# A change to a kernel

A Trainium2 kernel in raw Bass. Each change is traced through the code before it is run; then its result is given, and at the end why.

## The inputs

From the reference program:

~~~python
D_MODEL = 2048
BATCH = 1
SEQ = 256
DEPTH = 1
EPS = 1e-6
ROPE_THETA = 10000.0
Q_BLOCK = 128
MLA_HEADS = 8
MLA_Q_RANK = 768
MLA_KV_RANK = 512
MLA_NOPE = 128
MLA_ROPE = 64
MLA_V = 128
MLA_QK = MLA_NOPE + MLA_ROPE
DIFF_HEADS = 8
DIFF_HD = 64
DIFF_VD = 2 * DIFF_HD
PEER_HEADS = 8
PEER_NKEYS = 128
PEER_EXPERTS = PEER_NKEYS * PEER_NKEYS
PEER_QDIM = 256
PEER_HALF = PEER_QDIM // 2
PEER_TOPK = 16
PEER_CHUNK = 128
OFF_CQ = 0
OFF_CKV = OFF_CQ + MLA_Q_RANK
OFF_KR = OFF_CKV + MLA_KV_RANK
OFF_DQ = OFF_KR + MLA_ROPE
OFF_DK = OFF_DQ + DIFF_HEADS * 2 * DIFF_HD
OFF_DV = OFF_DK + DIFF_HEADS * 2 * DIFF_HD
OFF_GATE = OFF_DV + DIFF_HEADS * DIFF_VD
IN_COLS = OFF_GATE + 2 * D_MODEL
DEPTH_2 = 2
RET_HEADS = 4
RET_HEAD_DIM = D_MODEL // 2 // RET_HEADS
RET_WIDTH = RET_HEADS * RET_HEAD_DIM
CONV_WIDTH = D_MODEL - RET_WIDTH
CONV_K = 3
RET_CHUNK = 128
EVEN_IN = 4 * RET_WIDTH + 4 * CONV_WIDTH
ATTN_HEAD_DIM = 64
ATTN_Q_HEADS = D_MODEL // ATTN_HEAD_DIM
WINDOW = 128
def setup_inputs(seed=0):
    out = dict(first_inputs(seed))
    for name, value in second_inputs(seed + 1).items():
        if name != "x":
            out[name + "_2"] = value
    return out
def setup_inputs(seed=0):
    import zlib
    import numpy as np
    out = dict(_drawn_inputs(seed))
    spreads = {}
    factors = {'b_gate': 4.206,
     'g_cq': 5.305,
     'g_ckv': 3.95,
     'od_norm_w_2': 8.0,
     'od_q_norm_w_2': 8.0,
     'od_k_norm_w_2': 8.0,
     'od_sinks_2': 56.242}
    for name, (base, spread) in spreads.items():
        noise = np.random.default_rng([zlib.crc32(name.encode()), seed]).standard_normal(out[name].shape)
        drawn = base * np.exp(spread * noise) if base else spread * noise
        out[name] = __import__('jax').numpy.asarray(drawn.astype(out[name].dtype))
    for name, factor in factors.items():
        out[name] = (out[name] * factor).astype(out[name].dtype)
    return out
~~~

## The kernel

This version passes the check below. Parts that the changes do not touch are left out, as marked.

~~~python
from contextlib import ExitStack
import concourse.bass as bass
from concourse import mybir
import numpy as np
P = 128
T = 256
D = 2048
F32, F32R, U32 = mybir.dt.float32, mybir.dt.float32r, mybir.dt.uint32
ALU, ACT, AX = mybir.AluOpType, mybir.ActivationFunctionType, mybir.AxisListType
EPS = 1e-6
RAW_SLOTS = 4
SPLIT_SLOTS = 2
# ... lines 13 to 15 left out
H = 8
NOPE, ROPE, VD = 128, 64, 128
# ... lines 18 to 33 left out
GEMMS = {"w_narrow": (1, 8), "w_att": (8, 8), "w_gate": (8, 8), "w_uq": (3, 3), "w_ukv": (4, 2), "w_oa": (4, 4),
# ... lines 35 to 40 left out
def route_slot(g, step):
    if g == 0:
        return 17 + step
    return 51 + ROUTE_NEXT * (g - 1) + step * (ROUTE_NEXT - 2) // ROUTE_PAIR
# ... lines 45 to 50 left out
QP_BANKS = [(0, 1, 6, 7), (2, 3, 4, 5)]
# ... lines 52 to 58 left out
for _name, _ in STREAM:
# ... lines 60 to 67 left out
def build(nc, a, out, x2_dram, gates_dram):
    with ExitStack() as ctx:
        def sb(name, cols, dt=F32):
            return ctx.enter_context(nc.sbuf_tensor(name, [P, cols], dt))
        def sem(name):
            return ctx.enter_context(nc.semaphore(name))
# ... lines 74 to 87 left out
        ident = sb("ident", P)
# ... lines 89 to 99 left out
        sums = sb("sums", 16)
        rsum = sb("rsum", 16)
        lam = sb("lam", 4)
# ... lines 103 to 121 left out
        DD = at(26.5, 2, 3072)
# ... lines 123 to 126 left out
        O_D = DD[:, :, 0:1024]
        SQ_D = at(94.5, 2, 1024)
        O1 = at(115.5, 2, 1024)
# ... lines 130 to 139 left out
        S_D = [at(82.5 + 1.625 * k, 386) for k in range(3)]
        PT_D = [at(87.5 + 1.5 * k, 384) for k in range(2)]
# ... lines 142 to 147 left out
        REP = at(17, 2, P)
        QPT = at(50.5, 16, T)
# ... lines 150 to 204 left out
        O3 = at(98, 2, D)
        JUNK3 = at(52, 2, W)
        bank = [ctx.enter_context(nc.psum_tensor(f"bank{b}", [P, 512], F32)) for b in range(8)]
# ... lines 208 to 218 left out
        turned = sem("turned")
# ... lines 220 to 225 left out
        norm_root = sem("norm_root")
        tm_ready = sem("tm_ready")
        region_free = sem("region_free")
        act_in = sem("act_in")
        act_out = sem("act_out")
        x2_saved = sem("x2_saved")
# ... lines 232 to 237 stand in the diff
        rstd_taken = sem("rstd_taken")
        low_out = sem("low_out")
        score_out = sem("score_out")
        zero_ready = sem("zero_ready")
        gates_zeroed = sem("gates_zeroed")
        routed = sem("routed")
# ... lines 244 to 267 left out
        def _(sp):
# ... lines 269 to 291 left out
            def load_x(q, part=0, parts=1):
                n = W // parts
                s = slice(q * W + part * n, q * W + part * n + n)
                sp.dma_start(X[:, :, s], a["x"].rearrange("(t p) d -> p t d", p=P)[:, :, s])\
                  .then_inc(x_in[4 if part else q], 16)
            def store(c):
                s = slice(c * W, c * W + W)
# ... lines 299 to 331 left out
        def _(gp):
# ... lines 333 to 339 left out
            load(ident[:, :], a["ident"], 0)
# ... lines 341 to 364 left out
            for h in range(H):
# ... lines 366 to 368 left out
                for t in range(2):
                    for k in range(TOPK):
                        c = t * P + h * TOPK + k
                        gp.indirect_dma_start(cells, bass.IndirectOffsetOnAxis(ap=place[:, c:c + 1], axis=0),
                                              picked[:, c:c + 1], None, compute_op=ALU.add).then_inc(scattered, 16)
            gp.wait_ge(scattered, 16 * 2 * TOPK * H)
# ... lines 375 to 394 left out
            row("k_norm", KN, 9)
            row("sinks", SINKS, 9)
            load(COS3, a["cos64"], 9)
            load(SIN3, a["sin64"], 9)
            load(BAND, a["band"], 9)
        SIDE_N = {0: 16, 1: 96, 2: 48, 3: 16, 4: 32, 5: 16, 6: 64, 7: 16, 9: 96, 10: 64}
# ... lines 401 to 419 stand in the diff
               dict(units=[diff_unit(u) for u in range(2 * H)], scale=DIFF_SCALE, mask=CAUSAL, S=S_D, PT=PT_D,
                    score_banks=(4,), turn_banks=(5,), value_banks=(6, 7)),
               dict(units=[swa_unit(h) for h in range(AH)], scale=None, mask=BAND, S=S_3, PT=PT_3,
                    score_banks=(4,), turn_banks=(5,), value_banks=(6,))]
        def values_at(A, u):
            return bank[A["value_banks"][u % len(A["value_banks"])]][:, 0:2 * A["units"][u]["vd"]]
        def seg(S, qb, sink):
            o, n = (0, 128) if qb == 0 else (129, 256)
            return S[:, o:o + n + (1 if sink else 0)]
        def cols(v, k):
            return [v[:, t, k * 128:k * 128 + 128] for t in range(2)]
        TURNS = {
# ... lines 432 to 437 left out
            "oa": [cols(O1, k) for k in range(8)],
            "ob": [cols(O_D, k) for k in range(8)],
# ... lines 440 to 449 left out
            "o3": [cols(O3, k) for k in range(16)],
# ... lines 451 to 455 left out
        def _(pe):
            turns = Count()
            ready = Count()
            def turn_pair(pair):
# ... lines 460 to 463 left out
                for k, tile in enumerate(pair):
                    for t in range(2):
                        mm = pe.transpose(dst[:, k * T + t * P:k * T + t * P + P], tile[t], ident[:, :])
                mm.then_inc(turned, 1)
            def gemm_chunk(name, c, i, body, width=W, beside=None, slot=0, first_wait=None, feed=None):
                _, nb = GEMMS[name]
# ... lines 470 to 474 left out
                for q in range(nb):
# ... lines 476 to 481 left out
                    for kk in range(2):
                        there = 2 * b + kk + 1 if i is None else i * (2 * body * nb) + (2 * b + kk + 1)
                        k = 2 * home(name, q) + kk
                        s = slice(kk * width, kk * width + width)
                        first, last = q == 0 and kk == 0, q == nb - 1 and kk == 1
# ... lines 487 to 490 left out
                        for t in range(2):
                            pe.matmul(acc[t], xh[t], h_[:, s], start=first, stop=False)
                            pe.matmul(acc[t], xl[t], h_[:, s], start=False, stop=False)
                        pe.wait_ge(lo_ready, there)
                        for t in range(2):
                            mm = pe.matmul(acc[t], xh[t], l_[:, s], start=False, stop=last)
                        if width == W:
                            mm.then_inc(block_used, 1)
                    if width < W:
                        mm.then_inc(block_used, 2)
                    if beside is not None:
                        beside(slot + q)
            def feeder(name, wait):
                todo = list(enumerate(pairs(name)))
# ... lines 505 to 532 left out
            def attention_steps(k):
                A, s = ATT[k], att[k]
                U = A["units"]
                def scores(u):
                    nb = len(A["score_banks"])
                    if u >= nb:
                        pe.wait_ge(s["masked"], u - nb + 1)
                    dst = bank[A["score_banks"][u % nb]]
                    qk = U[u]["qk"]
                    for o, q0, k0, n in ((0, 0, 0, 128), (128, 128, 0, 256)):
                        for j, (q, kk) in enumerate(qk):
                            mm = pe.matmul(dst[:, o:o + n], q[:, q0:q0 + 128], kk[:, k0:k0 + n], start=j == 0,
                                           stop=j == len(qk) - 1)
                    mm.then_inc(s["scores"], 1)
                def turn_probs(u):
                    pe.wait_ge(s["exp"], u + 1)
                    nb = len(A["turn_banks"])
                    if u >= nb:
                        pe.wait_ge(s["taken"], u - nb + 1)
                    dst = bank[A["turn_banks"][u % nb]]
                    S = A["S"][u % 3]
                    for j, o in enumerate((0, 129, 257)):
                        mm = pe.transpose(dst[:, j * P:j * P + P], S[:, o:o + 128], ident[:, :])
                    mm.then_inc(s["turned"], 1)
                def values(u):
                    pe.wait_ge(s["taken"], u + 1)
                    nb = len(A["value_banks"])
                    if u >= nb:
                        pe.wait_ge(s["out"], u - nb + 1)
                    pt, dst, vd, v = A["PT"][u % 2], values_at(A, u), U[u]["vd"], U[u]["v"]
                    pe.matmul(dst[:, 0:vd], pt[:, 0:128], v[0], start=True, stop=True)
                    pe.matmul(dst[:, vd:2 * vd], pt[:, 128:256], v[0], start=True, stop=False)
                    pe.matmul(dst[:, vd:2 * vd], pt[:, 256:384], v[1], start=False, stop=True).then_inc(s["pv"], 1)
                return scores, turn_probs, values
            def attention(k):
                scores, turn_probs, values = attention_steps(k)
                n = len(ATT[k]["units"])
                for step in range(n + 3):
                    if step == 2:
                        pe.wait_ge(chunk_out, FIRST_CHUNK["w_oa"])
                    if step < n:
                        scores(step)
                    if 2 <= step < n + 2:
                        turn_probs(step - 2)
                    if step >= 3:
                        values(step - 3)
                    if step in (5, 7, 9):
                        turn_oa(step // 2 - 2)
            def turn_oa(j):
                pe.wait_ge(att[0]["out"], 2 * j + 2)
# ... lines 583 to 585 left out
            pe.transpose(bank[6][:, 0:16], gain_rows[64:80, :], ident[64:80, 64:80]).then_inc(gains_turned, 1)
            def x_there(j):
                if j == 1:
                    pe.wait_ge(x_in[4], 16)
                elif j % 2 == 0:
                    pe.wait_ge(x_in[j // 2], 16)
            gemm_chunk("w_narrow", 0, None, 0, width=320, first_wait=turned_from(turns.n), feed=feeder("h1", x_there))
# ... lines 593 to 599 stand in the diff
                if 16 <= slot < 24:
# ... lines 601 to 614 stand in the diff
                    turn_pair(pairs("lat")[slot - 60])
            gemm("w_gate", tail=8, beside=beside_gate)
            first_lat = turns.n - 4
            turn_pair(pairs("lat")[4])
            def beside_ukv(slot):
                if slot == 5:
                    pe.wait_ge(tm_ready, ready.next())
                if slot >= 5:
                    turn_pair(pairs("ob")[slot - 5])
# ... lines 624 to 655 left out
            def qp_scores(c):
# ... lines 657 to 659 left out
                for t in range(2):
                    for j in range(4):
                        mm = pe.matmul(bank[QP_BANKS[c % 2][t]][:, j * P:j * P + P], QPT[:, 4 * c + j, t * P:t * P + P],
                                       KEYS[:, j % 2], start=True, stop=True)
                    mm.then_inc(score_mm, 1)
            def beside_qp(slot):
                if slot in (13, 21, 29, 37):
                    qp_scores(slot // 8 - 1)
                if slot == 13:
                    pe.wait_ge(tm_ready, ready.next())
                    for t in range(2):
                        mm = pe.transpose(bank[7][:, t * P:t * P + P], REP[:, t], ident[:, :])
                    mm.then_inc(rstd_turned, 1)
            first_h2 = turns.n - 6
            feed = late_feeder("h2", x2_there)
            def high_by_tokens(acc, h_, s, k, first):
                pe.matmul(acc[:, :], h_[:, s], xt[:, qp_tile(k)].rearrange("p w t -> p (w t)"), start=first, stop=False)
            def low_by_tokens(acc, l_, s, k, last):
                return pe.matmul(acc[:, 0:T], l_[:, s], xt_hi[:, qp_tile(k)], start=False, stop=last)
            for c in range(4):
                for q in range(8):
# ... lines 681 to 694 left out
                    for kk in range(2):
                        parts = [slice(kk * W + n * P, kk * W + n * P + P) for n in range(4)]
# ... lines 697 to 700 left out
                        for n in range(4):
                            mm = low_by_tokens(bank[QP_BANKS[c % 2][n]], l_, parts[n], 2 * q + kk, q == 7 and kk == 1)
                        mm.then_inc(block_used, 1)
                    beside_qp(8 * c + q)
            def expert_u(j, i):
# ... lines 706 to 710 left out
                for q in range(2):
                    b = FIRST["w_u"] + 2 * j + q
                    h_, l_ = hi[b % 2], lo[b % 2]
                    for half in range(2):
# ... lines 715 to 717 left out
                        for kk in tiles:
                            high_by_tokens(bank[6 + g % 2], h_, slice(kk * P, kk * P + P), 8 * q + kk, 8 * q + kk == 0)
                        pe.wait_ge(lo_ready, there if i is None else i * 8 + there)
                        for kk in tiles:
                            mm = low_by_tokens(bank[6 + g % 2], l_, slice(kk * P, kk * P + P), 8 * q + kk,
                                               8 * q + kk == 15)
                        mm.then_inc(block_used, 1)
# ... lines 725 to 731 left out
            def expert_v(j, i, first, last):
                for q in range(2):
# ... lines 734 to 739 left out
                    for n in range(2):
                        there = 2 * b + n + 1 if i is None else i * 8 + (2 * b + n + 1)
                        acc = [bank[4 * t + 2 * q + n][:, :] for t in range(2)]
                        s = slice(n * W, n * W + W)
                        pe.wait_ge(hi_ready, there)
                        if first and q == 1 and n == 0:
                            pe.wait_ge(added, N_EXPERT_TILES)
                        for t in range(2):
                            pe.matmul(acc[t], wh[t], h_[:, s], start=first, stop=False)
                            pe.matmul(acc[t], wl[t], h_[:, s], start=False, stop=False)
                        pe.wait_ge(lo_ready, there)
                        for t in range(2):
                            mm = pe.matmul(acc[t], wh[t], l_[:, s], start=False, stop=last)
                        mm.then_inc(block_used, 1)
# ... lines 754 to 764 left out
            def ret_scores(h):
# ... lines 766 to 769 left out
                for o, k0, q0, n in ((0, 0, 0, 256), (256, 128, 128, 128)):
                    for j in range(2):
                        mm = pe.matmul(bank[4 + h % 2][:, o:o + n], T2[:, 8 + 2 * h + j, k0:k0 + 128],
                                       T2[:, 2 * h + j, q0:q0 + n], start=j == 0, stop=j == 1)
                mm.then_inc(ret_mm, 1)
# ... lines 775 to 821 left out
            scores, turn_probs, values = attention_steps(2)
            qk_turns = Count()
            def turn_qk(pair):
# ... lines 825 to 827 left out
                for k, tile in enumerate(pair):
                    for t in range(2):
                        mm = pe.transpose(bank[7][:, k * T + t * P:k * T + t * P + P], tile[t], ident[:, :])
                mm.then_inc(qk_turned, 1)
            def beside_oin(slot):
# ... lines 833 to 836 left out
                g, part = divmod(slot - 16, 8)
# ... lines 838 to 842 left out
                if 0 <= u < AH:
                    if u % 8 == 0:
                        pe.wait_ge(qk_taken, 2 + 2 * (u // 8 + 1))
                    scores(u)
                if 0 <= u - 3 < AH:
                    turn_probs(u - 3)
                if 0 <= u - 5 < AH:
                    values(u - 5)
# ... lines 851 to 861 left out
        def _(act):
# ... lines 863 to 867 left out
            def done(ins):
                ins.then_inc(act_step, 1)
                act.wait_ge(act_step, steps.next())
            def split(b, i=None, per=0, width=BLOCK, parts=2):
# ... lines 872 to 878 left out
                for part in range(parts):
# ... lines 880 to 884 left out
                    c = slice(part * width // parts, (part + 1) * width // parts)
                    act.activation(hi[d][:, c], raw[s][:, c], ACT.Copy).then_inc(hi_ready, 2 // parts)
# ... lines 887 to 909 left out
            def gain_pair(name, g, j):
                n = turns.next()
                act.wait_ge(turned, n)
                for e in range(2):
                    k = 2 * home(name, j) + e
                    ins = act.activation(xt_hi[:, k], bank[4 + n % 2][:, e * T:e * T + T], ACT.Copy,
                                         scale=gain[:, g + 2 * j + e:g + 2 * j + e + 1])
                ins.then_inc(turn_hi, 1)
            def plain_pair(name, j):
                n = turns.next()
                act.wait_ge(turned, n)
                k = 2 * home(name, j)
                act.activation(xt_hi[:, k:k + 2], bank[4 + n % 2][:, :].rearrange("p (k t) -> p k t", t=T), ACT.Copy)\
# ... lines 923 to 948 left out
            def attention_steps(k):
                A, s = ATT[k], att[k]
                U = A["units"]
                def exp(u):
                    act.wait_ge(s["masked"], u + 1)
                    S = A["S"][u % 3]
                    for qb in range(2):
                        v = seg(S, qb, U[u]["sink"] is not None)
                        j = 2 * (u % 8) + qb
                        ins = act.activation(v, v, ACT.Exp, bias=nmax[:, j:j + 1], accum_out=sums[:, j:j + 1])
                    ins.then_inc(s["exp"], 1)
                def take(u):
                    act.wait_ge(s["turned"], u + 1)
                    if u >= 2:
                        act.wait_ge(s["pv"], u - 1)
                    src = bank[A["turn_banks"][u % len(A["turn_banks"])]]
                    act.activation(A["PT"][u % 2], src[:, 0:384], ACT.Copy).then_inc(s["taken"], 1)
                return exp, take
            def attention(k):
                exp, take = attention_steps(k)
                n = len(ATT[k]["units"])
                for step in range(n + 2):
                    if step < n:
                        exp(step)
                    if step >= 2:
                        take(step - 2)
                    if step in (6, 8):
                        plain_pair("w_oa", step // 2 - 3)
# ... lines 977 to 980 left out
            for k, g in enumerate(("g_norm2", "g_even", "g_odd", "g_final")):
# ... lines 982 to 984 left out
            done(act.activation(root[:, 0:1], eps[:, 0:1], ACT.Copy))
            split(0, width=640, parts=1)
            act.wait_ge(gains_ready, 1)
            def head_att(slot):
# ... lines 989 to 993 left out
                    else:
                        act.wait_ge(squared, 1)
                    square(X[:, t], JUNK, ss[:, t:t + 1])
                if slot == 5:
                    act.wait_ge(squared, 2)
                    act.activation(root[:, 0:2], ss[:, 0:2], ACT.Sqrt, bias=eps[:, 0:1], scale=1.0 / D)\
# ... lines 1000 to 1006 stand in the diff
                    act.activation(lam[:, 2:4], lam[:, 0:2], ACT.Exp).then_inc(act_out, 1)
                if slot == 16:
# ... lines 1009 to 1020 stand in the diff
                turns.next()
            gemm("w_gate", tail=8, beside=beside_gate)
            plain_pair("w_ukv", 0)
            plain_pair("w_ukv", 1)
            def beside_uq(slot):
                if slot == 0:
# ... lines 1027 to 1032 left out
                if slot == 8:
                    group_root(ss2[:, 0:16], root[:, 0:16], VD)
# ... lines 1035 to 1058 left out
            def beside_qp(slot):
# ... lines 1060 to 1063 left out
                if slot in (15, 23, 31, 39):
                    c = slot // 8 - 1
                    for t in range(2):
                        act.wait_ge(score_mm, 2 * c + t + 1)
                        act.activation(SCORES[:, 16 * t + 4 * c:16 * t + 4 * c + 4].rearrange("p a b -> p (a b)"),
                                       bank[QP_BANKS[c % 2][t]][:, :], ACT.Copy, scale=rs_h2[:, t:t + 1])\
# ... lines 1070 to 1079 left out
            def take_low(j, i=None):
# ... lines 1081 to 1084 left out
                act.activation(u_low[j % 2], bank[6 + (FIRST_CHUNK["w_u"] + j) % 2][:, T:2 * T], ACT.Copy)\
# ... lines 1086 to 1107 left out
            def high_weights(j, i):
# ... lines 1109 to 1117 left out
                act.activation(w_hi[j % 2][:, :], src, ACT.Copy).then_inc(whi_ready, 1)
# ... lines 1119 to 1137 left out
            def beside_ein(slot):
# ... lines 1139 to 1147 left out
                if 73 <= slot < 77:
# ... lines 1149 to 1151 left out
                    act.activation(xt_hi[:, 2 * j:2 * j + 2], T2[:, 8 + 2 * j:10 + 2 * j], ACT.Copy).then_inc(conv_hi, 1)
                if slot == 79:
                    plain_pair("w_eout", 4)
            def head_ein(slot):
                if 2 <= slot < 10:
                    n, t = divmod(slot - 2, 2)
# ... lines 1158 to 1186 left out
            exp, take = attention_steps(2)
            def beside_oin(slot):
                if 0 <= slot - 27 < AH:
                    take(slot - 27)
                if 0 <= slot - 25 < AH:
                    exp(slot - 25)
# ... lines 1193 to 1202 left out
                g, part = divmod(slot - 16, 8)
# ... lines 1204 to 1224 left out
        def _(dve):
# ... lines 1226 to 1229 left out
            def done(ins):
                ins.then_inc(dve_step, 1)
                dve.wait_ge(dve_step, steps.next())
            def split(b, i=None, per=0, width=BLOCK, parts=2):
# ... lines 1234 to 1236 left out
                for part in range(parts):
                    there = 2 * b + (2 // parts) * (part + 1)
                    dve.wait_ge(hi_ready, there if i is None else i * (2 * per) + there)
                    c = slice(part * width // parts, (part + 1) * width // parts)
# ... lines 1241 to 1243 left out
            def gemm(name, take, head=0, tail=0, beside=None, beside_head=None, feed=None, spread=False):
# ... lines 1245 to 1249 left out
                def chunk(c, i):
# ... lines 1251 to 1266 left out
                    ins = take(c, i, 0, bank[2 * (g % 2)])
                    if spread:
                        owed.append(lambda: take(c, i, 1, bank[2 * (g % 2) + 1]).then_inc(chunk_out, 1))
                        return
                    ins = take(c, i, 1, bank[2 * (g % 2) + 1])
# ... lines 1272 to 1280 left out
            def span(c, i, o=0):
                return slice(o + c * W, o + c * W + W) if i is None else bass.ds(i * (2 * W) + (o + c * W), W)
# ... lines 1283 to 1309 left out
            def sum_squares(n):
                dve.wait_ge(squared, n)
                done(dve.tensor_reduce(ss[:, 0:2], ssq[:, 0:8].rearrange("p (t n) -> p t n", t=2), AX.X, ALU.add))
                dve.sem_inc(norm_in, 1)
            def root_to(dst):
                dve.wait_ge(norm_root, roots.next())
                done(dve.reciprocal(dst, root[:, 0:2]))
            def turn_halves(low, high, cols):
                n = turns.next()
                dve.wait_ge(turned, n)
                dve.tensor_copy(low, bank[4 + n % 2][0:64, 0:cols])
                dve.tensor_copy(high, bank[4 + n % 2][64:128, 0:cols]).then_inc(turn_out, 1)
            def turn_take(name, dst, j):
                k = len(pairs(name)[j])
                n = turns.next()
                dve.wait_ge(turned, n)
# ... lines 1326 to 1330 left out
            def norm(src, dst, gain, ask=True, ask_next=False):
                if ask:
                    dve.sem_inc(norm_in, 2)
                for t in range(2):
                    dve.wait_ge(norm_root, roots.next())
                    done(dve.reciprocal(rstd[:, t:t + 1], root[:, t:t + 1]))
# ... lines 1337 to 1340 left out
            def rope(src, dst, n, d, cos, sin, scratch):
# ... lines 1342 to 1348 left out
                for x in dst:
                    ins = dve.tensor_tensor(x, src, rot, ALU.add)
                done(ins)
            def heads(v, n):
                return v.rearrange("p (n d) -> p n d", n=n)
            def attention_steps(k):
                A, s = ATT[k], att[k]
                U = A["units"]
                def mask(u):
# ... lines 1358 to 1364 stand in the diff
                    scale = U[u]["norm"] or [A["scale"]] * 2
                    dve.scalar_tensor_tensor(out=S[:, 0:128], in0=acc[:, 0:128], scalar=scale[0],
                                             in1=A["mask"][:, 0:128], op0=ALU.mult, op1=ALU.add)
                    done(dve.scalar_tensor_tensor(out=S[:, 129:385], in0=acc[:, 128:384], scalar=scale[1],
                                                  in1=A["mask"][:, 128:384], op0=ALU.mult, op1=ALU.add))
                    for qb in range(2):
                        j = 2 * (u % 8) + qb
                        ins = dve.tensor_reduce(nmax[:, j:j + 1], seg(S, qb, sink is not None), AX.X, ALU.max,
                                                negate=True)
                    ins.then_inc(s["masked"], 1)
                def take(u):
                    dve.wait_ge(s["pv"], u + 1)
# ... lines 1377 to 1391 stand in the diff
                mask, take = attention_steps(k)
                n = len(ATT[k]["units"])
                for step in range(n + 3):
                    if step < n:
                        mask(step)
                    if step >= 3:
                        take(step - 3)
                    if step in (6, 8, 10):
                        plain_pair("w_oa", step // 2 - 3)
                dve.wait_ge(att[k]["out"], n)
            def gate(j):
                n, g = divmod(j, GATE_GROUP)
# ... lines 1404 to 1423 left out
                    for t in range(2):
                        v = CQV[:, t, 512:832]
                        ins = dve.tensor_scalar(v, v, rs_h1[:, t:t + 1], None, ALU.mult)
                    done(ins)
            def take_att(c, i, t, acc):
                dst = DD[:, t, span(c - 2, i)] if c >= 2 else CQV[:, t, 0:512] if c else CQV[:, t, 832:1344]
                return dve.tensor_scalar(dst, acc[:, :], rs_h1[:, t:t + 1], None, ALU.mult)
# ... lines 1431 to 1437 stand in the diff
                    dve.wait_ge(chunk_out, FIRST_CHUNK["w_gate"])
                if slot < 12:
                    t, part = divmod(slot, 6)
                    q = heads(DD[:, t, 0:2048], 32)
                    rot = heads(JUNK, 32)
                    h = slice(16 * (part % 2), 16 * (part % 2) + 16)
# ... lines 1444 to 1451 left out
                    if part in (4, 5):
                        done(dve.tensor_tensor(q[:, h], q[:, h], rot[:, h], ALU.add))
                if slot == 12:
# ... lines 1455 to 1459 left out
                    done(dve.tensor_reduce(lam[:, 0:2], JUNK[:, 0:128].rearrange("p (a d) -> p a d", a=2), AX.X,
                                           ALU.add))
# ... lines 1462 to 1467 left out
                if slot == 15:
                    dve.wait_ge(act_out, gives.next())
                    done(dve.tensor_tensor(lam[:, 0:1], lam[:, 3:4], lam[:, 2:3], ALU.subtract))
                    done(dve.tensor_scalar(lam[:, 0:1], lam[:, 0:1], -LAMBDA_INIT, None, ALU.add))
                if slot == 19:
                    norm(CQV[:, :, 0:QR], CQV[:, :, 0:QR], G_CQ, ask=False, ask_next=True)
                if slot == 24:
                    norm(CQV[:, :, 832:1344], CQV[:, :, 832:1344], G_CKV, ask=False)
                if 17 <= slot < 25:
                    j = slot - 17
                    if j < 4:
                        turn_take("diff", TT_D, j)
# ... lines 1480 to 1491 stand in the diff
                    plain_pair("w_uq", slot - 61)
            def take_gate(c, i, t, acc):
# ... lines 1494 to 1500 stand in the diff
            plain_pair("w_ukv", 0)
            plain_pair("w_ukv", 1)
            def beside_uq(slot):
                if slot < 4:
                    t = slot // 2
                    if slot % 2 == 0:
                        done(dve.tensor_tensor(SQ_D[:, t], O_D[:, t], O_D[:, t], ALU.mult))
                    else:
                        done(dve.tensor_reduce(ss2[:, 8 * t:8 * t + 8], heads(SQ_D[:, t], 8), AX.X, ALU.add))
                if slot == 4:
                    dve.sem_inc(norm_in, 1)
            def beside_ukv(slot):
                if slot == 1:
                    dve.wait_ge(norm_root, roots.next())
                    done(dve.reciprocal(rstd[:, 0:16], root[:, 0:16]))
                if 1 <= slot < 5:
                    t = (slot - 1) // 2
                    o = heads(O_D[:, t], 8)
# ... lines 1519 to 1534 left out
            def beside_ob(slot):
                if slot == 0:
                    for t in range(2):
                        rope(heads(CQV[:, t, 768:832], 1),
                             [KR2[:, t, 64 * w:64 * w + 64].unsqueeze(1) for w in range(2)], 1, 64, COS[:, t],
                             SIN[:, t], O1[:, 0])
                    dve.memset(KR_LOW[64:128, :], 0.0)
                    done(dve.memset(KR_HIGH[0:64, :], 0.0))
                if slot in (1, 2):
                    t = slot - 1
                    q = heads(QM[:, t], 8)[:, :, 128:192]
                    rope(q, [heads(QRO[:, t], 8)], 8, 64, COS[:, t], SIN[:, t], O1[:, 0])
# ... lines 1547 to 1564 left out
            def take_a(c, i, t, acc):
# ... lines 1566 to 1568 left out
                return dve.tensor_tensor(MERGED[:, t, s], g, GATES[:, t, D + c * W:D + c * W + W], ALU.add)
# ... lines 1570 to 1574 left out
            gemm("w_out", lambda c, i, t, acc: dve.tensor_tensor(X2[:, t, span(c, i)], acc[:, :], X2[:, t, span(c, i)],
                                                                  ALU.add),
# ... lines 1577 to 1579 left out
            def beside_qp(slot):
# ... lines 1581 to 1592 left out
                if 0 <= c < 4 and n < 4:
                    if n == 0:
                        dve.wait_ge(block_used, 2 * (FIRST["w_qp"] + 8 * (c + 1)))
                    dve.tensor_reduce(QPT[:, 4 * c + n],
                                      bank[QP_BANKS[c % 2][n]][:, :].rearrange("p (w t) -> p t w", w=2), AX.X, ALU.add).then_inc(qpt_out, 1)
                    if n == 3:
                        dve.sem_inc(chunk_out, 1)
            def top16(lists, v, v2, val, idx):
# ... lines 1601 to 1605 left out
                spots = list(enumerate(lists))
# ... lines 1607 to 1622 left out
            in_cell = lambda v, h: v.rearrange("p (t h k) -> p t h k", t=2, h=H)[:, :, h]
            wide = lambda v: v.unsqueeze(3).to_broadcast([P, 2, 16, 16])
            def route_head(h):
# ... lines 1626 to 1630 left out
                for t in range(2):
                    k = 16 * t + 2 * h
                    ins = dve.tensor_tensor(CAND[:, t].rearrange("p (a b) -> p a b", a=16),
                                            VALS[:, k].unsqueeze(2).to_broadcast([P, 16, 16]),
                                            VALS[:, k + 1].unsqueeze(1).to_broadcast([P, 16, 16]), ALU.add)
# ... lines 1636 to 1654 left out
                for half, pick in enumerate((PICK_A, PICK_B)):
# ... lines 1656 to 1660 left out
                for pick, dst in ((PICK_A, ROW), (PICK_B, COL)):
                    for t in range(2):
                        ins = dve.tensor_reduce(dst[:, t, 16 * h:16 * h + 16], pick[:, t], AX.X, ALU.add)
                done(ins)
                yield
                for t in range(2):
                    c = slice(t * P + 16 * h, t * P + 16 * h + 16)
                    ins = dve.tensor_scalar(place_f[:, c], ROW[:, t, 16 * h:16 * h + 16], float(T), token[:, t:t + 1],
                                            ALU.mult, ALU.add)
                done(ins)
                cell = in_cell(place_f, h)
                done(dve.scalar_tensor_tensor(out=cell, in0=COL[:, :, 16 * h:16 * h + 16], scalar=float(P * T), in1=cell,
                                              op0=ALU.mult, op1=ALU.add))
                dve.tensor_copy(in_cell(place[:, :], h), cell)
                yield
            def give_pair(g):
                dve.wait_ge(act_out, gives.n)
                for h in (2 * g, 2 * g + 1):
                    ins = dve.tensor_reduce(of_head(GS.unsqueeze(2), h), of_head(EXPG, h), AX.X, ALU.add)
                done(ins)
                for h in (2 * g, 2 * g + 1):
                    gs = of_head(GS.unsqueeze(2), h)
                    ins = dve.reciprocal(gs, gs)
# ... lines 1684 to 1688 left out
            def routing():
                done(dve.tensor_tensor(PICK_P, ident[:, :], iota[:, :], ALU.mult))
                done(dve.tensor_reduce(token[:, 0:1], PICK_P, AX.X, ALU.add))
                done(dve.tensor_scalar(token[:, 1:2], token[:, 0:1], float(P), None, ALU.add))
                for g in range(4):
                    step = 0
                    for h in (2 * g, 2 * g + 1):
                        for _ in route_head(h):
                            step += 1
                            yield g, step
                    give_pair(g)
                    step += 1
# ... lines 1701 to 1712 left out
            def add_u(j, i=None):
# ... lines 1714 to 1716 left out
                dve.tensor_tensor(dst, acc[:, 0:T], u_low[j % 2], ALU.add).then_inc(u_sum, 1)
# ... lines 1718 to 1744 left out
            def add_x2(n):
                for t in range(2):
                    s = slice(n * W, n * W + W)
                    dve.tensor_tensor(X3[:, t, s], bank[4 * t + n][:, :], H2[:, t, s], ALU.add).then_inc(x3_in, 1)
# ... lines 1749 to 1768 left out
            def beside_ein(slot):
# ... lines 1770 to 1772 left out
                if slot < 12:
                    t, part = divmod(slot, 6)
# ... lines 1775 to 1788 left out
                    if part == 5:
                        done(dve.tensor_tensor(q[:, :, h:RD], q[:, :, h:RD], sq2[:, :, h:RD], ALU.add))
# ... lines 1791 to 1806 left out
                if slot == 35:
                    done(dve.tensor_reduce(ss2[:, 0:8], sq2, AX.X, ALU.add))
                    dve.sem_inc(norm_in, 1)
                if slot == 37:
                    dve.wait_ge(norm_root, roots.next())
                    done(dve.reciprocal(rstd[:, 0:8], root[:, 0:8]))
                if slot in (37, 39):
                    h = slice(0, 4) if slot == 37 else slice(4, 8)
# ... lines 1815 to 1823 left out
                if 41 <= slot < 45:
                    n = turns.next()
                    j = slot - 41
                    dve.wait_ge(turned, n)
# ... lines 1828 to 1831 left out
                if 46 <= slot < 52:
                    tap, half = divmod(slot - 46, 2)
                    for k in range(4 * half, 4 * half + 4):
# ... lines 1835 to 1838 left out
                        else:
                            ins = dve.scalar_tensor_tensor(out=T2[:, k], in0=z, scalar=w, in1=T2[:, k], op0=ALU.mult,
                                                           op1=ALU.add)
# ... lines 1842 to 1847 left out
                if 71 <= slot < 75:
                    n = turns.next()
                    j = slot - 71
                    dve.wait_ge(turned, n)
# ... lines 1852 to 1868 left out
            def head_ein(slot):
# ... lines 1870 to 1876 left out
                if 10 <= slot < 14:
                    t, half = divmod(slot - 10, 2)
# ... lines 1879 to 1912 left out
            add_x3 = lambda c, i, t, acc: dve.tensor_tensor(X3[:, t, span(c, i)], acc[:, :], X3[:, t, span(c, i)],
                                                            ALU.add)
# ... lines 1915 to 1917 left out
            gemm("w_eout", lambda c, i, t, acc: dve.scalar_tensor_tensor(
                out=X3[:, t, span(c, i)], in0=X3[:, t, span(c, i)], scalar=rs_f[:, t:t + 1], in1=acc[:, :],
                op0=ALU.mult, op1=ALU.add), tail=4, beside=beside_eout,
                feed=feed_even)
            mask, take = attention_steps(2)
# ... lines 1923 to 1939 left out
            def beside_oin(slot):
                if 0 <= slot - 24 < AH:
                    mask(slot - 24)
                if 0 <= slot - 29 < AH:
                    take(slot - 29)
# ... lines 1945 to 1961 left out
                if slot == 9:
                    dve.wait_ge(sq_ready, 2)
                    for t in range(2):
                        ins = dve.tensor_reduce(ss3[:, t, 32:36], heads(SQ3[:, t, 0:256], 4), AX.X, ALU.add)
                    done(ins)
                    dve.sem_inc(norm_in, 1)
                if slot == 11:
                    dve.wait_ge(norm_root, roots.next())
                    done(dve.reciprocal(rs3[:, :, 32:36], rt3[:, :, 32:36]))
# ... lines 1971 to 1974 left out
                if slot in (12, 13):
# ... lines 1976 to 1981 left out
                    for w in range(2):
                        ins = dve.tensor_tensor(k3[:, :, w], k, rot, ALU.add)
# ... lines 1984 to 1988 left out
                g, part = divmod(slot - 16, 8)
                if 0 <= g < AKV:
# ... lines 1991 to 1996 left out
                    if part == 1:
                        dve.wait_ge(sq_ready, 2 * (g + 2))
                        for t in range(2):
                            ins = dve.tensor_reduce(ss3[:, t, 8 * g:8 * g + 8], heads(SQ3[:, t], 8), AX.X, ALU.add)
# ... lines 2001 to 2003 left out
                    if part in (2, 3):
                        t = part - 2
                        done(mul(q[t], COSQ[:, t].unsqueeze(1).to_broadcast([P, 8, 64])))
                        done(dve.tensor_tensor(q[t], q[t], rot[t], ALU.add))
                    if part == 3:
                        ready()
                        dve.wait_ge(norm_root, roots.next())
                        done(dve.reciprocal(rs, rt3[:, :, 8 * g:8 * g + 8]))
# ... lines 2012 to 2014 left out
                if slot in (63, 64, 68):
                    c = {63: 0, 64: 1, 68: 2}[slot]
                    dve.wait_ge(act_out, gives.next())
                    done(mul(O3[:, :, 512 * c:512 * c + 512], P3[:, :, 2560 + 512 * c:3072 + 512 * c]))
# ... lines 2019 to 2064 left out
def prepare(v):
# ... lines 2066 to 2068 left out
    att = np.concatenate([w_in[:, ckv:kr], w_in[:, cq:512], w_in[:, dq:gate]], 1)
# ... lines 2070 to 2105 left out
~~~

## The check

Each version is built for the chip and then run in the instruction-level simulator with its race detector on. The run must end, and the outputs must be finite and agree with the reference within bounds. A version can fail by a data race, a semaphore race, a deadlock, NaN or inf, wrong values, a read of memory that it has not written, or a refusal by the build. The simulator fills memory that was never written with NaN and refuses most reads of bytes that still belong to an earlier tile.

## Change 1, to the kernel above

~~~diff
--- before.py
+++ after.py
@@ -232,6 +232,7 @@
         out_saved = sem("out_saved")
         att = [{n: sem(f"att{k}_{n}") for n in ("scores", "masked", "exp", "turned", "taken", "pv", "out")}
                for k in range(3)]
+        mixed = sem("mixed")
         score_mm = sem("score_mm")
         qpt_out = sem("qpt_out")
         rstd_turned = sem("rstd_turned")
@@ -401,19 +402,19 @@
         def mla_unit(h):
             return dict(qk=[(TT[:, h], TT[:, 12 + h]), (TT[:, 8 + h // 2], KR_HIGH if h % 2 else KR_LOW)],
                         v=[KV[:, t, h * 256 + 128:h * 256 + 256] for t in range(2)],
-                        o=[O1[:, t, h * 128:h * 128 + 128] for t in range(2)], add=False, vd=128, sink=None,
+                        o=[O1[:, t, h * 128:h * 128 + 128] for t in range(2)], vd=128, sink=None,
                         norm=None)
         def diff_unit(u):
             h, w = u // 2, u % 2
             return dict(qk=[(TT_D[:, h], (K_HIGH if w else K_LOW)[:, h])],
                         v=[DD[:, t, 2048 + h * 128:2048 + h * 128 + 128] for t in range(2)],
-                        o=[O_D[:, t, h * 128:h * 128 + 128] for t in range(2)], add=w == 1, vd=128, sink=None,
+                        o=[O_D[:, t, h * 128:h * 128 + 128] for t in range(2)], vd=128, sink=None,
                         norm=None)
         def swa_unit(h):
             g = h // (AH // AKV)
             return dict(qk=[(T3[:, h // 2], KZ3[:, g, h % 2])],
                         v=[P3[:, t, 2304 + g * 64:2304 + g * 64 + 64] for t in range(2)],
-                        o=[O3[:, t, h * 64:h * 64 + 64] for t in range(2)], add=False, vd=64, sink=h,
+                        o=[O3[:, t, h * 64:h * 64 + 64] for t in range(2)], vd=64, sink=h,
                         norm=[RS3[:, 36 * t + h:36 * t + h + 1] for t in range(2)])
         ATT = [dict(units=[mla_unit(h) for h in range(H)], scale=MLA_SCALE, mask=CAUSAL, S=S_1, PT=PT_1,
                     score_banks=(0, 1), turn_banks=(2, 3), value_banks=(6, 7)),
@@ -593,7 +594,22 @@
             pe.wait_ge(side[10], SIDE_N[10])
             pe.transpose(bank[7][:, 0:64], gain_rows[0:64, :], ident[0:64, 0:64]).then_inc(gains_turned, 1)
             gemm("w_att", head=2)
-            scores, turn_probs, values = attention_steps(1)
+            diff_scores, _, _ = attention_steps(1)
+            def turn_mixed(h):
+                pe.wait_ge(mixed, h + 1)
+                if h >= 1:
+                    pe.wait_ge(att[1]["taken"], h)
+                for j, o in enumerate((0, 129, 257)):
+                    mm = pe.transpose(bank[5][:, j * P:j * P + P], S_D[2 * h % 3][:, o:o + 128], ident[:, :])
+                mm.then_inc(att[1]["turned"], 1)
+            def values_of(h):
+                pe.wait_ge(att[1]["taken"], h + 1)
+                if h >= 2:
+                    pe.wait_ge(att[1]["out"], h - 1)
+                pt, dst, v = PT_D[h % 2], values_at(ATT[1], h), ATT[1]["units"][2 * h]["v"]
+                pe.matmul(dst[:, 0:VD], pt[:, 0:128], v[0], start=True, stop=True)
+                pe.matmul(dst[:, VD:2 * VD], pt[:, 128:256], v[0], start=True, stop=False)
+                pe.matmul(dst[:, VD:2 * VD], pt[:, 256:384], v[1], start=False, stop=True).then_inc(att[1]["pv"], 1)
             def beside_gate(slot):
                 if slot == 16:
                     pe.wait_ge(tm_ready, ready.next())
@@ -601,14 +617,16 @@
                     turn_pair(pairs("diff")[slot - 16])
                 if slot == 25:
                     pe.wait_ge(turn_out, turns.n)
-                if slot >= 25:
-                    u, odd = divmod(slot - 25, 2)
-                    if not odd and u < 2 * H:
-                        scores(u)
-                    if odd and 0 <= u - 1 < 2 * H:
-                        turn_probs(u - 1)
-                    if odd and 0 <= u - 2 < 2 * H:
-                        values(u - 2)
+                if slot >= 25 and slot % 2 == 1:
+                    u = (slot - 25) // 2
+                    if u < 2 * H:
+                        diff_scores(u)
+                    h, step = divmod(u - 3, 2)
+                    if 0 <= h < H and step == 0:
+                        turn_mixed(h)
+                    h, step = divmod(u - 4, 2)
+                    if 0 <= h < H and step == 0:
+                        values_of(h)
                 if slot == 60:
                     pe.wait_ge(tm_ready, ready.next())
                 if slot >= 60:
@@ -1000,7 +1018,12 @@
                        .then_inc(norm_root, 1)
             gemm("w_narrow", feed=whole(lambda j: gain_pair("w_narrow", G_H1, j)))
             gemm("w_att", head=2, beside_head=head_att)
-            exp, take = attention_steps(1)
+            diff_exp, _ = attention_steps(1)
+            def take_mixed(h):
+                act.wait_ge(att[1]["turned"], h + 1)
+                if h >= 2:
+                    act.wait_ge(att[1]["pv"], h - 1)
+                act.activation(PT_D[h % 2], bank[5][:, 0:384], ACT.Copy).then_inc(att[1]["taken"], 1)
             def beside_gate(slot):
                 if slot == 14:
                     act.wait_ge(act_in, gives.next())
@@ -1009,12 +1032,12 @@
                     norm(CQV[:, :, 0:QR], QR)
                 if slot == 21:
                     norm(CQV[:, :, 832:1344], KVR)
-                if slot >= 27:
-                    u, odd = divmod(slot - 27, 2)
-                    if not odd and 0 <= u - 1 < 2 * H:
-                        take(u - 1)
-                    if not odd and u < 2 * H:
-                        exp(u)
+                h, step = divmod(slot - 32, 4)
+                if 0 <= h < H and step == 0:
+                    take_mixed(h)
+                u, odd = divmod(slot - 27, 2)
+                if 0 <= u < 2 * H and not odd:
+                    diff_exp(u)
                 if slot >= 61:
                     plain_pair("w_uq", slot - 61)
             for pair in pairs("diff"):
@@ -1358,7 +1381,7 @@
                     S, sink = A["S"][u % 3], U[u]["sink"]
                     dve.wait_ge(s["scores"], u + 1)
                     if u >= 3:
-                        dve.wait_ge(s["turned"], u - 2)
+                        dve.wait_ge(s["turned"], (u - 3) // 2 + 1 if k == 1 else u - 2)
                     acc = bank[A["score_banks"][u % len(A["score_banks"])]]
                     if sink is not None:
                         dve.tensor_copy(S[:, 128:386:257], SINKS[:, sink:sink + 1].to_broadcast([P, 2]))
@@ -1377,15 +1400,9 @@
                     j = 2 * (u % 8)
                     vd, o = U[u]["vd"], U[u]["o"]
                     done(dve.reciprocal(rsum[:, j:j + 2], sums[:, j:j + 2]))
-                    if U[u]["add"]:
-                        done(dve.tensor_scalar(rsum[:, j:j + 2], rsum[:, j:j + 2], lam[:, 0:1], None, ALU.mult))
                     for t in range(2):
                         acc = values_at(A, u)[:, t * vd:(t + 1) * vd]
-                        if U[u]["add"]:
-                            ins = dve.scalar_tensor_tensor(out=o[t], in0=acc, scalar=rsum[:, j + t:j + t + 1], in1=o[t],
-                                                           op0=ALU.mult, op1=ALU.add)
-                        else:
-                            ins = dve.tensor_scalar(o[t], acc, rsum[:, j + t:j + t + 1], None, ALU.mult)
+                        ins = dve.tensor_scalar(o[t], acc, rsum[:, j + t:j + t + 1], None, ALU.mult)
                     ins.then_inc(s["out"], 1)
                 return mask, take
             def attention(k):
@@ -1431,7 +1448,28 @@
             gemm("w_att", take_att, head=2, beside_head=head_att)
             dve.wait_ge(side[2], SIDE_N[2])
             mul = lambda v, w: dve.tensor_tensor(v, v, w, ALU.mult)
-            mask, take = attention_steps(1)
+            diff_mask, _ = attention_steps(1)
+            def mix(h):
+                dve.wait_ge(att[1]["exp"], 2 * h + 2)
+                j = 4 * (h % 4)
+                first, second = S_D[2 * h % 3], S_D[(2 * h + 1) % 3]
+                ratio = rsum[:, j + 2:j + 4]
+                done(dve.reciprocal(ratio, sums[:, j + 2:j + 4]))
+                done(dve.scalar_tensor_tensor(out=ratio, in0=ratio, scalar=lam[:, 0:1], in1=sums[:, j:j + 2],
+                                              op0=ALU.mult, op1=ALU.mult))
+                for qb, cols_ in enumerate((slice(0, 128), slice(129, 385))):
+                    ins = dve.scalar_tensor_tensor(out=first[:, cols_], in0=second[:, cols_],
+                                                   scalar=rsum[:, j + 2 + qb:j + 3 + qb], in1=first[:, cols_],
+                                                   op0=ALU.mult, op1=ALU.add)
+                ins.then_inc(mixed, 1)
+            def take_of(h):
+                dve.wait_ge(att[1]["pv"], h + 1)
+                j = 4 * (h % 4)
+                done(dve.reciprocal(rsum[:, j:j + 2], sums[:, j:j + 2]))
+                for t in range(2):
+                    ins = dve.tensor_scalar(ATT[1]["units"][2 * h]["o"][t], values_at(ATT[1], h)[:, t * VD:(t + 1) * VD],
+                                            rsum[:, j + t:j + t + 1], None, ALU.mult)
+                ins.then_inc(att[1]["out"], 1)
             def beside_gate(slot):
                 if slot == 0:
                     dve.wait_ge(side[1], SIDE_N[1])
@@ -1480,12 +1518,15 @@
                     else:
                         turn_halves(K_LOW[0:64, 2 * j - 8:2 * j - 6].rearrange("p a b -> p (a b)"),
                                     K_HIGH[64:128, 2 * j - 8:2 * j - 6].rearrange("p a b -> p (a b)"), 2 * T)
-                if slot >= 26:
-                    u, odd = divmod(slot - 26, 2)
-                    if not odd and u < 2 * H:
-                        mask(u)
-                    if odd and 0 <= u - 2 < 2 * H:
-                        take(u - 2)
+                u, odd = divmod(slot - 26, 2)
+                if 0 <= u < 2 * H and not odd:
+                    diff_mask(u)
+                h, step = divmod(slot - 31, 4)
+                if 0 <= h < H and step == 0:
+                    mix(h)
+                h, step = divmod(slot - 34, 4)
+                if 0 <= h < H and step == 0:
+                    take_of(h)
                 if slot == 25:
                     ready()
                 if slot >= 61:
@@ -1494,7 +1535,7 @@
                 return dve.scalar_tensor_tensor(out=GATES[:, t, span(c, i)], in0=acc[:, :], scalar=rs_h1[:, t:t + 1],
                                                 in1=B_GATE[:, span(c, i)], op0=ALU.mult, op1=ALU.add)
             gemm("w_gate", take_gate, tail=8, beside=beside_gate)
-            dve.wait_ge(att[1]["out"], 2 * H)
+            dve.wait_ge(att[1]["out"], H)
             dve.wait_ge(chunk_out, FIRST_CHUNK["w_uq"])
             dve.sem_inc(act_in, 1)
             gives.next()
~~~

### Trace

1. The diff, in order.
- New semaphore `mixed`.
- The units lose `add`.
- PE: `turn_mixed(h)` transposes `S_D[2h%3]` into bank 5. `values_of(h)` multiplies `PT_D[h%2]` into bank 6 or 7. Both run once per head, on odd slots.
- ACT: `take_mixed(h)` copies bank 5 to `PT_D` at slot 32+4h. `diff_exp(u)` runs at 27+2u.
- DVE `mask`: the `turned` threshold becomes (u-3)//2+1 for k==1. `take` loses its add branch.
- DVE: `mix(h)` at slot 31+4h works on `S_D`, `rsum`, `sums` and `lam`. `take_of(h)` at 34+4h writes O_D.
- The final wait is `out` >= H.

2. Is the algebra right? `ratio` = lam·s1/s2, and first += ratio·second. `take_of` multiplies by 1/s1, giving S1V/s1 + lam·S2V/s2, as before. For u=2h, exp uses j = 2(2h%8) = 4(h%4); the second unit uses j+2. `mix` and `take_of` use these same columns. The slices 0:128 and 129:385 match what `mask` writes and what the transposes at 0, 129 and 257 read. The values agree.

3. `mix` on DVE: `done` follows the reciprocal and the ratio product, so both same-engine reads of fresh scalars are fenced. Its first line waits `exp` >= 2h+2, which covers both S tiles and both pairs of sums. `lam` was finished at slot 15 with `done`. All operands lie in SBUF, which VectorE may read. Nothing is stale here.

4. Reuse of S, three tiles. mask(3) overwrites tile 0 (u=0) and waits `turned` >= 1, which is turn_mixed(0), its last reader. mask(4) overwrites tile 1, read by mix(0), and also waits for 1; that transpose itself waited for `mixed` 1. mask(15) replaces u=12 (h=6) and waits for 7. Every middle case gives h+1. The new threshold closes this.

5. Reuse of `sums`: exp(8) rewrites columns 0:2 at slot 43. It waits `masked` 9, and mask(8) stands at DVE slot 42, after take_of(0) at 34, whose reciprocal was fenced. mix(0) read columns 0:4 at slot 31, also fenced. Ordered.

6. Could the rings deadlock? For h=0: scores(0) PE 25, mask(0) DVE 26, exp(0) ACT 27, exp(1) ACT 29, mix(0) DVE 31, turn_mixed(0) PE 31, take_mixed(0) ACT 32, values_of(0) PE 33, take_of(0) DVE 34. PE and DVE now meet in the same slot 31. DVE would have to need PE work past beside(31) for a cycle. scores(3) precedes turn_mixed(0) at PE slot 31, and mask(3) comes only at DVE slot 32. Splits with two buffers need only earlier blocks, whose `block_used` stands before `beside`. The DVE loop body is left out; no printed line shows a cycle. At h=7 the slots are 59, 59, 60, 61 and 62, inside the 64 slots.

7. PT_D and banks 6 and 7: take_mixed(2) waits `pv` >= 1, so values_of(0) has read `PT_D[0]`. values_of(2) waits `out` >= 1, so take_of(0) has read bank 6. Counts end at 8 for `pv`, `out`, `taken` and `turned`. The tail wait `out` >= H is right.

8. Bank 5 within the attention: turn_mixed(h) waits `taken` >= h, so the earlier copy is finished. This holds for h=1 to 7. Who waits for the last copy, `taken` = 8? Only values_of(7): u-4 = 14 gives u=18, slot 25+36 = 61.

9. What else writes bank 5 then? From slot 60 PE calls `turn_pair(pairs("lat")[slot - 60])`. Readers of such pairs use `bank[4 + n % 2]` after `wait_ge(turned, n)`. Counting pairs: h1 for `w_narrow`, 8 blocks of two tiles, gives 8. "diff" at slots 16 to 23 gives 8, taken by DVE at slots 17 to 24. The gain transposes use banks 6 and 7 and do not count. Slot 60 is therefore n=17, and 4+17%2 = bank 5.

10. The removed block: values(15) had 25+2·17+1 = slot 60, and stood before `if slot == 60` in `beside_gate`. It waited `taken` >= 16, so ACT's last copy out of bank 5 was complete before lat pair 0 wrote there. Its replacement comes at slot 61, one slot after that write. So the protecting wait has moved behind the write.

11. Does another wait order the slot-60 write after take_mixed(7)?
- `pe.wait_ge(tm_ready, ready.next())` at slot 60: the DVE `ready()` for the latents is at slot 25, far earlier, and says nothing of ACT.
- turn_mixed(7) at slot 59 waits `taken` >= 7 only, then makes `turned` 8, which ACT needs to begin the eighth copy.
- Block 60's matmuls wait `hi_ready` for block 60. ACT issues split(0) ahead of its loops, so split(60) should belong to the round before beside(60), where the copy stands. The loop body is left out, so this is one place an order could hide.
- `turn_pair`'s own waits (lines 460 to 463) are left out. A natural guard concerns consumers of earlier pairs, n=15, finished by DVE about slot 23; the printed passing code took its `taken` order from values(15).

12. The consequence: PE writes all 512 columns of bank 5 while ACT may be reading columns 0:384 for take_mixed(7). Engines are independent, and the Trainium skill's PSUM page calls a TensorE write with a ScalarE access in the same bank × quadrant a collision. Block 60's matmuls may in practice give ACT time, but elapsed time is not an order, and the detector looks for order.

13. Bank 4, pair 18 at slot 61: mask(15) read it at DVE slot 56, and PE's wait `mixed` >= 8 follows that on DVE's FIFO queue and behind fences. Safe. Pair 19 (slot 62, bank 5) follows the wait for `taken` 8 at slot 61. Only pair 17 is exposed.

14. Weighing: algebra, S rotation, sums, PT and value banks all hold. The fault is the bank-5 write at slot 60, unordered with ScalarE's last copy because the `taken` wait slid to slot 61. Values are likely to remain right, so the race report should come first. The remaining doubt is the hidden loop order and the hidden lines of `turn_pair`. A data race is the forecast.

Verdict before the run: it fails with a data race (chance of passing: 13 in 100).

### Result

The version failed with a data race.

~~~text
PsumBankConflict: PSUM bank conflict (core 0): Activation READ(bank5) and the earlier PE WRITE(bank5) both use PSUM bank 5, partitions 0-31, and nothing orders them: the earlier instruction is PE instruction #1743 and engine Activation is only synchronized with PE instructions through #1727.
Prior Instruction I-3666 :  PE Matmult out=[dt.float32@bank5_set+384:[[512, 128], [1, 128]]] in=[dt.float32@ident_set:[[128, 128], [1, 128]], dt.float32@hall_set+5568:[[32768, 128], [1, 128]]] start_tensor_calc=True stop_tensor_calc=True is_transpose=True tile_size=(128, 128) tile_position=(0, 0)  update:S[turned]++1
Current Instruction I-15532 : ACT Activation wait:S[att1_pv]>=6 out=[dt.float32@hall_set+22784:[[32768, 128], [1, 384]]] in=[dt.float32@bank5_set:[[512, 128], [1, 384]], 0, 1, 0] func=ActivationFunctionType.Copy  update:S[att1_taken]++1
~~~

## Trying a fix

Steps 9 to 12 found this fault. The ACT read waiting `att1_pv` >= 6 is `take_mixed(7)`, and PE #1743, writing bank 5 at +384 with `turned`++, ends lat pair 0 at slot 60. ACT knows PE only through #1727. A `taken` >= H wait before that pair restores the lost order.

~~~diff
--- before.py
+++ after.py
@@ -630,4 +630,5 @@
                 if slot == 60:
                     pe.wait_ge(tm_ready, ready.next())
+                    pe.wait_ge(att[1]["taken"], H)
                 if slot >= 60:
                     turn_pair(pairs("lat")[slot - 60])
~~~

The eighth `taken` increment follows the last copy out of bank 5, so the pair's writes come after it. That copy needs `turned` 8 from PE slot 59 and `pv` 6 from slot 53, both already issued. The new risk is a deadlock: PE slot 60 now waits for ACT slot 60. Two split buffers should need nothing past block 60, but the loop is left out. A second hidden race remains possible; a pass is likely. Chance of passing: 88 in 100.

The patched version passed the check.

The run confirms that the added wait closes the reported conflict and that no deadlock or second fault follows in the simulator; the patched version was not run on a chip. It cures the fault. It gives up letting lat pair 0, and the PE work queued behind it, run beside ScalarE's last copy. Issuing `values_of(7)` at slot 60, before `turn_pair`, would supply the same wait. The try's naming of pair 0 and its view of the split buffers rest partly on left-out lines.

## Why change 1 failed

A TensorE write and a ScalarE read of one PSUM bank and quadrant need an order, even at disjoint columns; the message reports such a pair without one, and the Trainium skill's PSUM page gives the rule. Before the change, `values(15)` supplied it by waiting `taken` >= 16 ahead of `turn_pair`. A chip could be harmed too (not run): a collision gives wrong reads and error 1004, and the pair's other transposes overwrite columns 0:384.

The trace in hindsight. The forecast was right, by the true cause. Steps 9 and 10 decided it. One guess missed: step 14 expected values to remain right (step 12 thought block 60's matmuls might give ACT time), but the message calls the PE write the earlier instruction and the ScalarE read the current one, so in the simulated run the write came before the copy's read. Step 11 rested on left-out lines: the order of the gemm loop around block 60 and `turn_pair`'s own waits. The failing run settles both doubts, since neither orders the eighth copy before the write. Step 6 found no cycle in the printed lines only; the patched version, which adds just one wait, settles that the schedule does not deadlock in the simulator. Step 13 left pair 17 as the only exposed one, and the patched version bears that out.

To carry over. When a step that makes a wait moves to a later slot or is dropped, list each later user of a PSUM bank that the wait protected, and check that this wait or another one still gives the order before that user's first access to the bank.
